# A change to a kernel

A Trainium2 kernel in Tile. Each change is traced through the code before it is run; then its result is given, and at the end why.

## The inputs

From the reference program:

~~~python
D_MODEL = 1024
BATCH = 1
SEQ = 512
DEPTH = 1
N_META = 16
EPS = 1e-6
D_HY = 512
HY_GROUPS = 8
HY_SHORT = 3
HY_EMB = 33
HY_BANDS = (HY_EMB - 1) // 2
HY_FFN = 64
HY_TARGET = 1e-2
HY_DECAY_HI = 0.3
HY_DECAY_LO = 1.5
D_RG = 1024
RG_HEADS = 8
RG_HEAD_DIM = D_RG // RG_HEADS
RG_CONV = 4
RG_C = 8.0
PEER_HEADS = 8
N_KEYS = 128
N_EXPERTS = N_KEYS * N_KEYS
D_KEY = 256
D_HALF = D_KEY // 2
PEER_TOPK = 16
PEER_CHUNK = 16
D_IN = 3 * D_HY + 2 * D_RG + 2 * D_MODEL
kernel_name = 'hybrid_hyena_rglru_peer_encoder'
~~~

The reference program's inputs, by name, type and shape:

~~~text
x: float32 [1, 512, 1024]
meta: float32 [16, 1024]
g_final: float32 [1024]
g_mix: float32 [1, 1024]
w_in: float32 [1, 1024, 5632]
b_gate: float32 [1, 2048]
hy_conv_w: float32 [1, 3, 1536]
hy_conv_b: float32 [1, 1536]
hy_w1: float32 [1, 33, 64]
hy_b1: float32 [1, 64]
hy_w2: float32 [1, 64, 64]
hy_b2: float32 [1, 64]
hy_w3: float32 [1, 64, 1024]
hy_b3: float32 [1, 1024]
hy_freq: float32 [1, 2, 64]
hy_skip: float32 [1, 512]
hy_out: float32 [1, 512, 1024]
rg_conv_w: float32 [1, 2, 4, 1024]
rg_conv_b: float32 [1, 2, 1024]
rg_gate_w: float32 [1, 2, 2, 8, 128, 128]
rg_gate_b: float32 [1, 2, 2, 1024]
rg_lambda: float32 [1, 2, 1024]
rg_out: float32 [1, 1024, 1024]
w_out: float32 [1, 1024, 1024]
g_ffn: float32 [1, 1024]
peer_wq: float32 [1, 1024, 2048]
peer_keys: float32 [1, 8, 2, 128, 128]
peer_u: float32 [1, 16384, 1024]
peer_v: float32 [1, 16384, 1024]
~~~

## The kernel

This version passes the check below. Parts that the changes do not touch are left out, as marked.

~~~python
import math
from contextlib import ExitStack
import numpy as np
import concourse.bass as bass
import concourse.tile as tile
from concourse import mybir
F32 = mybir.dt.float32
F16 = mybir.dt.float16
U32 = mybir.dt.uint32
AF = mybir.ActivationFunctionType
OP = mybir.AluOpType
AX = mybir.AxisListType
# ... lines 13 to 16 left out
META = 16
L = SEQ + META
HL = L // 2
EPS = 1e-6
D_HY = 512
FFN = 64
# ... lines 23 to 27 left out
NF = FN * FC
EC = 88
NCAND = 50
TG = 64
TD = SEQ - TG
CH = 16
NCH = TD // CH
S_N = 64.0
S_W = 2048.0
# ... lines 37 to 42 left out
S_XC = 32.0
S_RGW = 512.0
S_YR = 16.0
S_M = 32.0
S_KEY = 512.0
# ... lines 48 to 57 left out
class Kernel:
    def __init__(self, ctx, tc, a, out, dbg=None):
        self.ctx, self.tc, self.nc, self.a, self.out = ctx, tc, tc.nc, a, out
        self.dbg = dbg
        self.keep = ctx.enter_context(tc.tile_pool(name="keep", bufs=1))
        self.wp = ctx.enter_context(tc.tile_pool(name="wp", bufs=1))
# ... lines 64 to 69 left out
    def dump(self, name, ap):
        if self.dbg is not None and name in self.dbg:
            self.nc.sync.dma_start(self.dbg[name], ap)
    def split(self, hi, lo, src, s):
        self.nc.scalar.activation(hi, src, AF.Copy, scale=s)
        self.nc.vector.scalar_tensor_tensor(lo, src, s, hi, op0=OP.mult, op1=OP.subtract)
    def mm3(self, ps, lh, ll, rh, rl, first, last):
        mm = self.nc.tensor.matmul
        mm(ps, lh, rh, start=first, stop=False)
# ... lines 79 to 84 stand in the diff
            src, s, n, dst = self.jobs[self.nl]
            t = self.wp.tile([128, D], F32, name="wf", bufs=self.WF)
            self.nc.sync.dma_start(t[:, :n], src)
            self.loaded[self.nl] = t
            self.nl += 1
    def w_prep(self, upto):
        while self.nr <= min(upto, len(self.jobs) - 1):
            i = self.nr
            self.w_load(i)
            src, s, n, dst = self.jobs[i]
            t = self.loaded.pop(i)
            if dst is None:
                h = self.wp.tile([128, 2, D], F16, name="wh", bufs=self.WH)
                hi, lo = h[:, 0, :n], h[:, 1, :n]
                self.ready[i] = h
            else:
                hi, lo = dst()
                self.ready[i] = None
            self.split(hi, lo, t[:, :n], s)
            self.nr += 1
            self.w_load(i + self.WF)
    def w_get(self, i):
        self.w_prep(i + self.WH - 2)
        return self.ready.pop(i)
    def sumsq(self, pool, ps, x, n, c):
# ... lines 110 to 114 left out
        for h in range(halves):
            nc.tensor.matmul(ps[:, h, :w], self.ones, sq[:, h * w:(h + 1) * w], start=c == 0, stop=c == 7)
    def rsqrt_mean(self, pool, ps, n, y):
        nc = self.nc
        halves = 2 if n > 512 else 1
        ms = pool.tile([128, n], F32, name="ms")
        t = pool.tile([128, n], F32, name="rt")
# ... lines 122 to 131 stand in the diff
        for c in range(9):
            if c < 8:
                nt = pool.tile([128, n], F32, name="nt_" + g, tag=tag, bufs=2)
                nc.vector.scalar_tensor_tensor(nt, x(c), self.vec(g, c), rs, op0=OP.mult, op1=OP.mult)
                nc.scalar.activation(dst[:, 0, c, :], nt, AF.Copy, scale=S_N)
            if prev is not None:
# ... lines 138 to 143 left out
    def sin_args(self, pool, ps, bias, freq):
        nc = self.nc
        arg = pool.tile([FFN, L], F32, name="arg", tag="arg", bufs=2)
        kk = pool.tile([FFN, L], F32, name="kk", tag="arg", bufs=2)
        nc.vector.tensor_scalar(arg.rearrange("p (h w) -> p h w", h=2), ps, bias, freq, op0=OP.add, op1=OP.mult)
# ... lines 149 to 158 left out
    def filter_mlp(self, p, psum, layer, hs, h1, h2):
        nc = self.nc
        o = L
        lhs, rhs, dst = ((hs[:33, o:o + FFN], hs[:33, :L], h1), (hs[:FFN, o + FFN:o + 2 * FFN], h1, h2[:FFN, :]))[layer]
        b = o + 2 * FFN + layer
# ... lines 164 to 174 stand in the diff
        nc.vector.tensor_tensor(w3[:, D_HY:], wf, w3[:, D_HY:], OP.subtract)
        def mms(j):
            n = min(FC, L - j * FC)
            ps = psum.tile([128, 2, 512], F32, name="ps_k", tag="pg")
            for h in range(2):
                nc.tensor.matmul(ps[:n, h, :], h2[:, j * FC:j * FC + n], w3[:, h * D_HY:(h + 1) * D_HY],
                                 start=True, stop=True)
            return ps
        def taps(j, ps):
            n = min(FC, L - j * FC)
            for s in range(2):
                kp = p.tile([FC, D_HY], F32, name="kp", bufs=4)
                nc.vector.tensor_tensor(kp[:n], ps[:n, s, :], dec[:n, j, :], OP.mult)
                if j == 0 and s == 0:
                    kp0 = kp
                    continue
                if j == 0:
                    nc.vector.tensor_tensor(kp[0:1], kp[0:1], kp0[0:1], OP.add)
                    nc.vector.tensor_scalar(kp[0:1], kp[0:1], 0.5, None, op0=OP.mult)
                    nc.vector.tensor_copy(kp0[0:1], kp[0:1])
                    self.split(pq[:n, 0, 0, j, :], pq[:n, 0, 1, j, :], kp0[:n], S_K)
                self.split(pq[:n, s, 0, j, :], pq[:n, s, 1, j, :], kp[:n], S_K)
        prev = None
        for j in range(FN):
            ps = mms(j)
            if prev is not None:
                taps(*prev)
            prev = (j, ps)
            yield
        taps(*prev)
        yield
    def filter_dft(self, p, psum, hy, pq, kri):
        nc, a = self.nc, self.a
        kcs = []
        def load(f):
            if f < FN:
                kc = p.tile([FC, 2, 2, FN, FC], F16, name="kc", bufs=3)
                nc.sync.dma_start(kc, a["kdft"][f])
                kcs.append(kc)
        for f in range(2):
            load(f)
        yield
        for f in range(FN):
# ... lines 218 to 220 left out
            for s in range(2):
                for j in range(FN):
                    n = min(FC, L - j * FC)
                    self.mm3(ps[:FC, s, :], kc[:n, s, 0, j, :], kc[:n, s, 1, j, :],
                             pq[:n, s, 0, j, :], pq[:n, s, 1, j, :], j == 0, j == FN - 1)
            kr = hy.tile([FC, 2, D_HY], F32, name="kri", tag="kr", bufs=FN + 1)
            nc.scalar.activation(kr, ps[:FC], AF.Copy, scale=1.0 / (S_K * S_C))
            kri.append(kr)
            yield
    def flush_evac(self):
        if self.evac is not None:
            f, self.evac = self.evac, None
            f()
    def proj(self, psum, full, evac, bg=()):
        nc = self.nc
        w = self.w_get(self.wi)
        self.wi += 1
        ps = psum.tile([128, 2, 512], F32, name="ps_p", tag="pp")
        n = self.n
        for c in range(8):
            lh, ll = w[:, 0, c * 128:(c + 1) * 128], w[:, 1, c * 128:(c + 1) * 128]
            if full:
                for x, y in ((lh, 0), (lh, 1), (ll, 0)):
                    for h in range(2):
                        nc.tensor.matmul(ps[:, h, :HL], x, n[:, y, c, h * HL:(h + 1) * HL],
                                         start=(c == 0 and x is lh and y == 0), stop=(c == 7 and x is ll))
            else:
                self.mm3(ps[:, 0, :], lh, ll, n[:, 0, c, META:], n[:, 1, c, META:], c == 0, c == 7)
        self.flush_evac()
        self.evac = lambda: evac(ps)
        for g in bg:
            next(g, None)
    def front(self, xt, acc):
        nc, tc, a, keep = self.nc, self.tc, self.a, self.keep
        ctx = ExitStack()
        psum = ctx.enter_context(tc.tile_pool(name="psf", bufs=2, space=PSUM))
# ... lines 257 to 259 left out
        def add(src, s, n=D, dst=None):
            jobs.append((src, s, n, dst))
# ... lines 262 to 289 left out
        for i in range(4):
            jobs.append((a["wq"][i], S_W, D, None))
        for i in range(2):
            jobs.append((a["keys"][:, i * D:(i + 1) * D], S_KEY, D,
                         lambda i=i: (self.ksv[:, 0, i * D:(i + 1) * D], self.ksv[:, 1, i * D:(i + 1) * D])))
        for i in range(4, 16):
            jobs.append((a["wq"][i], S_W, D, None))
        self.u0 = len(jobs)
        for i in range(128):
            jobs.append((a["peer_u"][i], S_W, D, None))
        self.v0 = len(jobs)
        for i in range(128):
            jobs.append((a["peer_v"][i], S_V, D, None))
        self.vt = keep.tile([128, NVEC], F32, name="vt")
        self.ones = keep.tile([128, 128], F32, name="ones")
        nc.gpsimd.memset(self.ones, 1.0)
        n = fr.tile([128, 2, 8, L], F16, name="n", tag="n")
        self.n = n
        y_hy = fr.tile([128, 2, 4, SEQ], F16, name="y_hy")
        p2 = ctx.enter_context(ExitStack())
        hy = p2.enter_context(tc.tile_pool(name="hy", bufs=1))
# ... lines 311 to 320 stand in the diff
        nc.sync.dma_start(self.ident, a["ident"])
        for name, shape, dt in (("iota", [128, 128], F16), ("iof", [128, NCAND], F32), ("sel", [128, 2, 128], F32),
                                ("fold", [128, TG], F32)):
            t = keep.tile(shape, dt, name=name)
            nc.gpsimd.dma_start(t, a[name])
            setattr(self, name, t)
        h1 = fp.tile([FFN, L], F32, name="h1")
# ... lines 328 to 345 stand in the diff
        def conv3(ps, blk, dst, lo):
            pad = hy.tile([128, L + 2], F32, name="pad", bufs=2)
            nc.gpsimd.memset(pad[:, 0:1], 0.0)
            nc.gpsimd.memset(pad[:, L + 1:L + 2], 0.0)
            nc.scalar.activation(pad[:, 1:L + 1].rearrange("p (h w) -> p h w", h=2), ps[:, :, :HL], AF.Copy,
                                 scale=1.0 / (S_N * S_W))
            m = L - lo
            nc.scalar.activation(dst, pad[:, 1 + lo:1 + lo + m], AF.Identity, scale=self.vec('hy_conv_w', 12 + blk),
                                 bias=self.vec('hy_conv_b', blk))
# ... lines 355 to 361 stand in the diff
            def ev_v(ps, i=i, pair=pair):
                pair["v"] = hy.tile([128, L], F32, name="vv", bufs=2)
                conv3(ps, 8 + i, pair["v"], 0)
            def ev_x(ps, i=i, pair=pair):
                xx = hy.tile([128, L], F32, name="xx", bufs=2)
# ... lines 367 to 373 stand in the diff
        self.dump("u", u)
        for _ in bg:
# ... lines 376 to 399 stand in the diff
        p2.close()
        l3 = ctx.enter_context(tc.tile_pool(name="l3", bufs=1))
        rgw = l3.tile([128, 2, 32, 128], F16, name="rgw")
        p3["rgw"] = rgw
        y_rg = l3.tile([128, 2, 8, SEQ], F16, name="y_rg")
        with tc.tile_pool(name="ru", bufs=1, side="right") as ru:
            rgx = {}
            gts = [[], []]
            def ev_r(ps, h):
# ... lines 409 to 411 left out
                nc.scalar.activation(t[:, 3:L + 3].rearrange("p (h w) -> p h w", h=2), ps[:, :, :HL], AF.Copy,
                                     scale=1.0 / (S_N * S_W))
                rgx[h] = t
            def ev_g(ps, o):
                t = l3.tile([128, SEQ], F32, name="ga", bufs=8) if o < 8 else \
                    rx.tile([128, SEQ], F32, name="gb", tag="gg", bufs=8)
                nc.scalar.activation(t, ps[:, 0, :], AF.Tanh, scale=0.5 / (S_N * S_W), bias=self.hbg[:, o:o + 1])
                gts[o // 8].append(t)
            bg = self.rglru(ru, psum, rgx, gelus, rgw, y_rg)
            for i, (kind, o) in enumerate(seq):
                if i == 2:
# ... lines 423 to 429 stand in the diff
                    self.proj(psum, False, lambda ps, o=o: ev_g(ps, o), b)
            self.flush_evac()
            for _ in bg:
                pass
        self.dump("yrg", y_rg)
        mp = ctx.enter_context(tc.tile_pool(name="mp", bufs=1, side="right"))
        mg = fr.tile([128, 2, 8, SEQ], F16, name="mg", tag="n")
        for i in range(8):
# ... lines 438 to 453 left out
            self.split(mg[:, 0, i, :], mg[:, 1, i, :], ma, 0.5 * S_M / (S_W * S_YR))
        self.dump("mg", mg)
        pn = psum.tile([128, 2, 512], F32, name="ps_n2", tag="pg")
        for i in range(8):
# ... lines 458 to 465 left out
            nc.vector.scalar_tensor_tensor(acc[:, i, :], ps[:, 0, :], 1.0 / (S_M * S_W), xt[:, i, META:],
# ... lines 467 to 472 left out
    def small_params(self):
        nc, keep = self.nc, self.keep
        self.hbg = keep.tile([128, 16], F32, name="hbg")
# ... lines 476 to 502 stand in the diff
        nc.vector.tensor_tensor(s, s, num, OP.add)
        self.sp4 = t16("sp4")
        self.spn = t16("spn")
        nc.vector.tensor_scalar(self.sp4, s, 4.0, None, op0=OP.mult)
        nc.vector.tensor_scalar(self.spn, s, -4.0, None, op0=OP.mult)
    def hyena_conv(self, psum, hy, u, x0, kri, y_hy):
        nc, tc, a = self.nc, self.tc, self.a
        with tc.tile_pool(name="hc", bufs=1, side="right") as p:
            ud = p.tile([EC, 2, 2, 3, NF], F16, name="ud")
            nc.sync.dma_start(ud, a["udft"])
            iv = p.tile([FC, 2, 2, FN, HL], F16, name="iv")
            nc.sync.dma_start(iv, a["idft"])
            eo = p.tile([EC, 2, 2, 3, D_HY], F16, name="eo")
            fold = []
            for i in range(4):
# ... lines 518 to 520 left out
                fold.append(f)
            yield
            def tr(s, j):
# ... lines 524 to 527 left out
                return lambda: self.split(eo[:, s, 0, j, :], eo[:, s, 1, j, :], pt[:EC, 0, :], S_E)
            ri = []
            def fwd(f):
# ... lines 531 to 536 left out
                def post():
                    t = p.tile([FC, 4, D_HY], F32, name="yt", bufs=1)
# ... lines 539 to 546 left out
                    rf = hy.tile([FC, 2, 2, D_HY], F16, name="ri", tag="kr", bufs=FN + 1)
                    for s in range(2):
                        self.split(rf[:, s, 0, :], rf[:, s, 1, :], t[:, 2 * s, :], S_Y / (S_E * S_C))
                    ri.append(rf)
                return post
            sc = 1.0 / (S_Y * S_C * 2 * L)
            def inv(i):
# ... lines 554 to 559 left out
                def post():
                    ye = p.tile([128, HL], F32, name="ye", bufs=1)
                    yv = p.tile([128, SEQ], F32, name="yv", bufs=1)
                    nc.scalar.activation(ye, ps[:, 0, :HL], AF.Copy, scale=sc)
                    q = HL - META
# ... lines 565 to 567 left out
                    nc.vector.scalar_tensor_tensor(yv, u[:, i, META:], self.vec('hy_skip', i), yv,
                                                   op0=OP.mult, op1=OP.add)
                    nc.vector.tensor_tensor(yv, yv, x0[:, i, :], OP.mult)
                    self.split(y_hy[:, 0, i, :], y_hy[:, 1, i, :], yv, S_YH)
                return post
            post = None
            for k in range(6):
                nxt = tr(*divmod(k, 3))
                if post is not None:
                    post()
                post = nxt
                if k % 2 == 1:
                    yield
            post()
            post = None
            for f in range(FN):
                nxt = fwd(f)
                if post is not None:
                    post()
                post = nxt
                yield
            post()
            yield
            post = None
            for i in range(4):
                nxt = inv(i)
                if post is not None:
                    post()
                post = nxt
                yield
            post()
            yield
    def rglru(self, p, psum, rgx, gelus, rgw, y_rg):
        nc = self.nc
        units = [(h, d) for h in range(8) for d in range(2)]
        def conv(h, d):
            xc = p.tile([128, L], F32, name="xc", bufs=3)
            x = rgx[h]
            w0 = 32 * d
            def sh(j):
                o = 3 - j if d == 0 else 3 + j
                return x[:, o:o + L]
            nc.scalar.activation(xc, sh(0), AF.Identity, scale=self.vec('rg_conv_w', w0 + h),
                                 bias=self.vec('rg_conv_b', d * 8 + h))
            for j in (1, 2, 3):
                nc.vector.scalar_tensor_tensor(xc, sh(j), self.vec('rg_conv_w', w0 + j * 8 + h), xc,
                                               op0=OP.mult, op1=OP.add)
            return xc
        def gates(h, d, xs):
            out = []
            for g in range(2):
                ps = psum.tile([128, 2, 512], F32, name="ps_g", tag="pg")
                un = d * 16 + g * 8 + h
                lh, ll = rgw[:, 0, un, :], rgw[:, 1, un, :]
                for wi, (w, y) in enumerate(((lh, 0), (lh, 1), (ll, 0))):
                    for hf in range(2):
                        nc.tensor.matmul(ps[:, hf, :HL], w, xs[:, y, hf * HL:(hf + 1) * HL],
                                         start=wi == 0, stop=wi == 2)
                out.append(ps)
            return out
        def acts(h, d, ps):
            th = []
            for g in range(2):
                un = d * 16 + g * 8 + h
                t = p.tile([128, L], F32, name="th", bufs=3)
                nc.scalar.activation(t.rearrange("p (h w) -> p h w", h=2), ps[g][:, :, :HL], AF.Tanh,
                                     scale=0.5 / (S_XC * S_RGW), bias=self.hrb[:, un:un + 1])
                th.append(t)
            return th
        def unit(h, d, xc, th):
            dh = d * 8 + h
            av = p.tile([128, L], F32, name="av", bufs=5)
            tv = p.tile([128, L], F32, name="tv", bufs=5)
            ix = p.tile([128, L], F32, name="ix", bufs=5)
            nc.scalar.activation(av, th[0], AF.Exp, scale=self.spn[:, dh:dh + 1], bias=self.spn[:, dh:dh + 1])
            nc.scalar.activation(tv, th[0], AF.Tanh, scale=self.sp4[:, dh:dh + 1], bias=self.sp4[:, dh:dh + 1])
            nc.vector.scalar_tensor_tensor(ix, th[1], 1.0, xc, op0=OP.add, op1=OP.mult)
            a2 = p.tile([128, L], F32, name="a2", tag="th", bufs=3)
            nc.scalar.activation(a2, av, AF.Square)
            nc.vector.scalar_tensor_tensor(tv, a2, 1.0, tv, op0=OP.add, op1=OP.mult)
            return av, tv, ix
        def batch(h0, us):
            for n, (av, tv, ix) in enumerate(us):
                nc.scalar.activation(tv, tv, AF.Sqrt, scale=0.25)
                e = 0 if n % 2 == 0 else L - 1
                nc.gpsimd.memset(tv[:, e:e + 1], 0.5)
            out = []
            for k in range(2):
                hs = []
                for d in range(2):
                    av, tv, ix = us[2 * k + d]
                    nc.vector.tensor_tensor(ix, ix, tv, OP.mult)
                    hh = p.tile([128, L], F32, name="hh", bufs=3)
                    r = slice(None) if d == 0 else slice(L - 1, None, -1)
                    nc.vector.tensor_tensor_scan(hh[:, r], av[:, r], ix[:, r], 0.0, OP.mult, OP.add)
                    hs.append(hh)
                s = hs[0][:, META:]
                nc.vector.tensor_tensor(s, s, hs[1][:, META:], OP.add)
                nc.vector.tensor_tensor(s, s, gelus[h0 + k], OP.mult)
                yield
                self.split(y_rg[:, 0, h0 + k, :], y_rg[:, 1, h0 + k, :], s, S_YR)
        xc = {0: conv(*units[0])}
        yield
        gp = {}
        us = []
        bat = None
        for k in range(len(units) + 1):
            th = acts(*units[k - 1], gp.pop(k - 1)) if k else None
            if k < len(units):
                xs = p.tile([128, 2, L], F16, name="xs", bufs=2)
                self.split(xs[:, 0, :], xs[:, 1, :], xc[k], S_XC)
                gp[k] = gates(*units[k], xs)
            if k:
                us.append(unit(*units[k - 1], xc.pop(k - 1), th))
            if k + 1 < len(units):
                xc[k + 1] = conv(*units[k + 1])
            if bat is not None and next(bat, 0) == 0:
                bat = None
            if len(us) == 4:
                bat = batch(units[k - 4][0], us)
                us = []
            yield
        if bat is not None:
            for _ in bat:
                yield
    def pull(self, dve, act):
        b = self.bud
        b[0] = min(b[0], 0.0) + dve
        b[1] = min(b[1], 0.0) + act
        while min(b) > 0 and self.bgq:
# ... lines 698 to 703 stand in the diff
                b[1] -= a
    def peer(self, acc):
# ... lines 706 to 710 left out
        xp = ctx.enter_context(tc.tile_pool(name="xp", bufs=1))
        self.xp = xp
        ks = xp.tile([128, 2, 16, 128], F16, name="ks")
        self.ksv = ks.rearrange("p s u j -> p s (u j)")
        w0, u0, v0 = self.w0, self.u0, self.v0
        x2 = xp.tile([128, 2, 8, SEQ], F16, name="x2")
        self.x2 = x2
        sctx = ctx.enter_context(ExitStack())
        psum = sctx.enter_context(tc.tile_pool(name="pss", bufs=1, space=PSUM))
        rctx = ctx.enter_context(ExitStack())
        sp = rctx.enter_context(tc.tile_pool(name="sp", bufs=1, side="right"))
        self.norm_apply(sp, "eq", lambda c: acc[:, c, :], 'g_ffn', self.rs2, x2, SEQ)
        self.dump("x2", x2)
        tv = xp.tile([128, 4, 16, TOPK], F32, name="tv")
        ti = xp.tile([128, 4, 16, TOPK], U32, name="ti")
        iota, iof, sel, fold = self.iota, self.iof, self.sel, self.fold
# ... lines 727 to 729 left out
        def scores(h):
            t = qp.tile([128, 2, 4, 128], F32, name="sc", bufs=4)
            for pr in range(2):
                ps = psum.tile([128, 512], F32, name="ps_s", tag="t", bufs=2)
                hp = 2 * h + pr
                for tt in range(4):
                    ts = slice(tt * 128, (tt + 1) * 128)
                    self.mm3(ps[:, ts], q[hp][:, 0, ts], q[hp][:, 1, ts], ks[:, 0, hp, :], ks[:, 1, hp, :],
                             True, True)
                nc.scalar.activation(t[:, pr], ps.rearrange("p (a b) -> p a b", a=4), AF.Copy,
                                     scale=1.0 / (S_N * S_KEY))
            return t
        def half_topk(h, t):
            for pr in range(2):
                for tt in (3, 0, 1, 2):
                    hp = 2 * h + pr
                    self.top16(qp, t[:, pr, tt, :], tv[:, tt, hp, :], ti[:, tt, hp, :], 128)
                    yield 1.3
        q = {}
        self.bud = [0.0, 0.0]
        for i in range(16):
# ... lines 751 to 755 left out
            if i == 3:
                self.w_prep(w0 + 6)
            if i % 2 == 1 and i >= 3:
                h = i // 2 - 1
                self.bgq.append(half_topk(h, scores(h)))
            q[i] = qp.tile([128, 2, SEQ], F16, name="q", bufs=4)
            self.split(q[i][:, 0, :], q[i][:, 1, :], ps, 1.0 / S_W)
# ... lines 763 to 772 left out
        self.gidx = None
# ... lines 774 to 776 left out
        vp = None
        gin, sin, pt = {}, {}, {}
        def gload(b):
            if b < 16:
                gin[b] = vp.tile([128, NCH, 8, CH], F32, name="gin", bufs=2)
                nc.sync.dma_start(gin[b], gd[:, :, 8 * b:8 * b + 8, :].rearrange("c p e t -> p c e t"))
        def sload(b):
            if b < 64:
                sin[b] = vp.tile([128, 2, TD], F32, name="sin", bufs=4)
                nc.sync.dma_start(sin[b], sd[b])
        def pprep(e):
# ... lines 788 to 793 left out
            f = vp.tile([128, TD], F32, name="pf", bufs=2)
# ... lines 795 to 797 left out
            pt[e] = vp.tile([128, 2, TD], F16, name="pt", bufs=4)
# ... lines 799 to 801 left out
        def gelu(e, ps):
            if e % 2 == 0:
                gs[0] = xp.tile([128, 2, TD], F32, name="gs", bufs=3)
            nc.scalar.activation(gs[0][:, e % 2, :], ps[:, :TD], AF.Gelu_apprx_tanh, scale=1.0 / (S_N * S_W))
            if e % 2 == 1:
                self.dq.append((sd[e // 2], gs[0]))
        prev, credit = None, 0.0
        def spill():
            while self.dq:
                nc.sync.dma_start(*self.dq.pop(0))
        for e in range(128):
# ... lines 813 to 821 left out
            self.pull(*self.PACE)
            credit = min(credit + self.GRATE, 1.0)
            if credit >= 1.0 and self.gidx is not None and self.gq:
# ... lines 825 to 827 left out
            if vp is None and (route not in self.bgq or e == self.ROUTED):
# ... lines 829 to 832 left out
                vp = ctx.enter_context(tc.tile_pool(name="vp", bufs=1, side="right"))
                e0 = e
                print("ROUTED AT", e)
                for b in range(3):
# ... lines 837 to 843 stand in the diff
        spill()
        sctx.close()
# ... lines 846 to 848 left out
        rate = (2 * TG + 5 - self.gsteps) / 118
        for e in range(128):
            pprep(e + 2)
            w = self.w_get(v0 + e)
            pp = pt.pop(e)
# ... lines 854 to 864 left out
                                     skip_group_check=True)
        for c in range(8):
# ... lines 867 to 875 stand in the diff
    GB = 4
    def gstep(self):
        self.gsteps += 1
        if next(self.gq[0], None) is None:
            self.gq.pop(0)
    def gather(self, table, j):
        r = self.xp.tile([128, D], F32, name="rows", bufs=self.GB)
        self.nc.gpsimd.indirect_dma_start(out=r, out_offset=None, in_=table,
                                          in_offset=bass.IndirectOffsetOnAxis(ap=self.gidx[:, j:j + 1], axis=0))
# ... lines 885 to 891 stand in the diff
        ps = psum.tile([128, 512], F32, name="ps_gi", tag="t", bufs=2)
        for k, src in enumerate((ef, w)):
# ... lines 894 to 911 stand in the diff
        yield 2.0
        junk = self.xp.tile([128, D], F32, name="junk", tag="acc2")
        for j in range(TG):
            if j + self.GB - 1 < TG:
                rows.append(self.gather(self.a["peer_un"], j + self.GB - 1))
            nc.vector.scalar_tensor_tensor(junk, rows.pop(0), 1.0, self.xn, op0=OP.mult, op1=OP.mult,
                                           accum_out=self.dots[:, j:j + 1])
            yield 1.15
        nc.scalar.activation(self.dots, self.dots, AF.Gelu_apprx_tanh, scale=1.0 / S_N)
        nc.vector.tensor_tensor(self.dots, self.dots, self.gg2, OP.mult)
        yield 0.1
    def gather_v(self):
        nc = self.nc
        self.acc2 = self.xp.tile([128, D], F32, name="acc2", tag="acc2")
        tab = self.a["peer_v"].rearrange("e p d -> (e p) d")
        rows = [self.gather(tab, j) for j in range(self.GB - 1)]
        for j in range(TG):
            if j + self.GB - 1 < TG:
                rows.append(self.gather(tab, j + self.GB - 1))
            r = rows.pop(0)
# ... lines 932 to 936 left out
            yield 1.15
# ... lines 938 to 945 left out
    def routing(self, p, psum, tv, ti, iota, iof, sel, gd):
        nc = self.nc
        eT = {}
        def select(tt):
            idx = p.tile([128, 16, TOPK], F32, name="idx")
            nc.vector.tensor_copy(idx, ti[:, tt])
# ... lines 952 to 954 left out
            py = p.tile([128, 8, NCAND], F32, name="py")
            tvv = tv[:, tt].rearrange("p (h r) k -> p h r k", r=2)
            yield 0.6
            for src, dst in ((tvv, cd), (idv, py)):
# ... lines 959 to 966 left out
                yield 1.0
            cv = p.tile([128, 8, TOPK], F32, name="cv")
            ci = p.tile([128, 8, TOPK], U32, name="ci")
            for h in range(8):
                self.top16(p, cd[:, h, :], cv[:, h, :], ci[:, h, :], NCAND)
                yield 0.9
            cif = p.tile([128, 8, TOPK], F32, name="cif")
            nc.vector.tensor_copy(cif, ci)
            ef = p.tile([128, 128], F32, name="ef")
            efv = ef.rearrange("p (h k) -> p h k", h=8)
            for h in range(8):
# ... lines 978 to 981 left out
                yield 0.95
                nc.vector.tensor_tensor(eq, eq, py[:, h, None, :].to_broadcast(shp), OP.mult)
                yield 1.0
                nc.vector.tensor_reduce(efv[:, h, :], eq, AX.X, OP.add)
                yield 1.0
            e12 = p.tile([128, 2, 128], F32, name="e12")
            nc.vector.tensor_scalar(e12[:, 0, :], ef, 1.0 / 128, -63.5 / 128, op0=OP.mult, op1=OP.add)
            nc.vector.tensor_scalar(e12[:, 0, :], e12[:, 0, :], MAGIC, -MAGIC, op0=OP.add, op1=OP.add)
            nc.vector.scalar_tensor_tensor(e12[:, 1, :], e12[:, 0, :], -128.0, ef, op0=OP.mult, op1=OP.add)
            t = p.tile([128, 8, TOPK], F32, name="sm_t")
            w = p.tile([128, 8, TOPK], F32, name="sm_w")
            z = p.tile([128, 8], F32, name="sm_z")
# ... lines 994 to 1000 stand in the diff
            nc.vector.tensor_tensor(w, w, t, OP.mult)
# ... lines 1002 to 1008 stand in the diff
            nc.tensor.transpose(pt[:, 256:384], w.rearrange("p h k -> p (h k)"), self.ident)
            et = p.tile([128, 4, 128], F32, name="et", bufs=2)
            gh = p.tile([128, 128], F16, name="gh", bufs=2)
            nc.scalar.activation(et[:, 0:2, :], pt[:, 0:256].rearrange("p (a b) -> p a b", a=2), AF.Copy)
            nc.scalar.activation(gh, pt[:, 256:384], AF.Copy, scale=S_G)
            nc.vector.tensor_copy(et[:, 2, :], gh)
            nc.vector.scalar_tensor_tensor(et[:, 3, :], pt[:, 256:384], S_G, gh, op0=OP.mult, op1=OP.subtract)
# ... lines 1016 to 1022 stand in the diff
        pend = []
        evac = []
        late = []
        st = {}
        def flush():
            if evac:
                evac.pop(0)()
            if not pend:
                return
            b, oh = pend.pop(0)
            ps = psum.tile([128, 4, 128], F32, name="ps_gt", tag="gt", bufs=3)
            for k in range(4):
                nc.tensor.matmul(ps[:, k, :], oh[:, k, 0, :], oh[:, k, 1, :], start=True, stop=False)
                nc.tensor.matmul(ps[:, k, :], oh[:, k, 0, :], oh[:, k, 2, :], start=False, stop=True)
            def ev():
                c, o = divmod(4 * b, CH)
                if o == 0:
                    st[c] = p.tile([128, 128, CH], F32, name="stg", bufs=3)
                nc.scalar.activation(st[c][:, :, o:o + 4].rearrange("p e t -> p t e"), ps, AF.Copy, scale=S_P / S_G)
# ... lines 1042 to 1053 stand in the diff
                    for s in range(2):
                        nc.scalar.activation(o2[:, k, 1 + s, :], b1, AF.Copy, scale=et2[:, 2 + s, t:t + 1])
                if self.NB:
# ... lines 1057 to 1063 stand in the diff
                    if k < self.NB:
                        nc.vector.tensor_scalar(b1, iota, et[:, 0, t:t + 1], None, op0=OP.is_equal)
                        late.append((oh, k, b1, et, t))
                        continue
                    nc.vector.scalar_tensor_tensor(oh[:, k, 1:3, :], iota[:, None, :].to_broadcast([128, 2, 128]),
# ... lines 1069 to 1081 stand in the diff
            for v in x:
                yield v
                c += r
                while c >= 1.0 and y is not None:
                    w = next(y, None)
                    if w is None:
                        y = None
                    else:
                        yield w
                    c -= 1.0
            if y is not None:
# ... lines 1093 to 1101 stand in the diff
                nc.scalar.activation(o2[:, k, 1 + s, :], b1, AF.Copy, scale=et2[:, 2 + s, t:t + 1])
        while pend or evac:
            flush()
            yield 0.1, 0.4
    def final(self, acc):
        nc, tc = self.nc, self.tc
        with tc.tile_pool(name="psn", bufs=1, space=PSUM) as psum, tc.tile_pool(name="fin", bufs=1) as p:
# ... lines 1109 to 1117 left out
def build(tc, a, out, dbg=None, stop=None):
    with ExitStack() as ctx:
        k = Kernel(ctx, tc, a, out, dbg)
        ctx.enter_context(tc.manual_schedule())
        xt = k.keep.tile([128, 8, L], F32, name="xt")
        acc = xt[:, :, META:]
        k.front(xt, acc)
# ... lines 1125 to 1132 left out
def constants():
# ... lines 1134 to 1161 left out
    zt = np.zeros((FFN + 1, L), np.float32)
# ... lines 1163 to 1165 left out
    dec = np.zeros((NF, D_HY), np.float32)
# ... lines 1167 to 1169 left out
    sel = np.zeros((128, 2, 128), np.float32)
# ... lines 1171 to 1224 left out
~~~

## The check

Each version is built for the chip and then run in the instruction-level simulator with its race detector on. The run must end, and the outputs must be finite and agree with the reference within bounds. A version can fail by a data race, a semaphore race, a deadlock, NaN or inf, wrong values, a read of memory that it has not written, or a refusal by the build. The simulator fills memory that was never written with NaN and refuses most reads of bytes that still belong to an earlier tile. Tile gives a tile its slot at its first write; tiles of one tag take their slots in the order in which the code first writes them, while other ready work may be reordered; a deadlock over slots is found when the kernel is built.

## Change 1, to the kernel above

~~~diff
--- before.py
+++ after.py
@@ -79,6 +79,7 @@
         mm(ps, lh, rl, start=False, stop=False)
         mm(ps, ll, rh, start=False, stop=last)
     WF = 3
+    RGP = 0.8
     WH = 4
     def w_load(self, upto):
         while self.nl <= min(upto, len(self.jobs) - 1):
@@ -122,10 +123,9 @@
         msv = ms.rearrange("p (h w) -> p h w", h=halves)
         nc.vector.tensor_scalar(msv, ps[:, :halves, :n // halves], 1.0 / D, EPS, op0=OP.mult, op1=OP.add)
         nc.scalar.activation(y, ms, AF.Abs_reciprocal_sqrt)
-        nc.vector.tensor_tensor(t, ms, y, OP.mult)
+        nc.vector.scalar_tensor_tensor(t, ms, -0.5, y, op0=OP.mult, op1=OP.mult)
         nc.vector.tensor_tensor(t, t, y, OP.mult)
-        nc.vector.tensor_scalar(t, t, -0.5, 1.5, op0=OP.mult, op1=OP.add)
-        nc.vector.tensor_tensor(y, y, t, OP.mult)
+        nc.vector.scalar_tensor_tensor(y, t, 1.5, y, op0=OP.add, op1=OP.mult)
     def norm_apply(self, pool, tag, x, g, rs, dst, n):
         nc = self.nc
         prev = None
@@ -164,11 +164,12 @@
         ps = psum.tile([128, 2, 512], F32, name="ps_f", tag="pg")
         for h in range(2):
             nc.tensor.matmul(ps[:FFN, h, :HL], lhs, rhs[:, h * HL:(h + 1) * HL], start=True, stop=True)
+        yield
         arg = self.sin_args(p, ps[:FFN, :, :HL], hs[:FFN, b:b + 1], hs[:FFN, b + 2:b + 3])
+        yield
         nc.scalar.activation(dst, arg, AF.Sin)
-    def filter_taps(self, p, psum, hs, h2, pq, dec):
+    def filter_taps(self, p, psum, w3, h2, pq, dec):
         nc, a = self.nc, self.a
-        w3 = hs[:, L + 2 * FFN + 4:]
         wf = p.tile([FFN + 1, D_HY], F32, name="w3f")
         nc.vector.tensor_copy(wf, w3[:, :D_HY])
         nc.vector.tensor_tensor(w3[:, :D_HY], wf, w3[:, D_HY:], OP.add)
@@ -311,10 +312,10 @@
         kri = []
         pf = ctx.enter_context(ExitStack())
         fp = pf.enter_context(tc.tile_pool(name="filt", bufs=1, side="right"))
-        hs = fp.tile([FFN + 1, L + 2 * FFN + 4 + 2 * D_HY], F32, name="hs")
-        nc.sync.dma_start(hs, a["hy_small"])
-        nc.sync.dma_start(xt[:, 0:4, :], a["ht"][:, 0:4, :])
-        nc.sync.dma_start(xt[:, 4:8, :], a["ht"][:, 4:8, :])
+        hs = fp.tile([FFN + 1, L + 2 * FFN + 4], F32, name="hs")
+        nc.sync.dma_start(hs, a["hy_small"][:, :L + 2 * FFN + 4])
+        for c in range(0, 8, 2):
+            nc.sync.dma_start(xt[:, c:c + 2, :], a["ht"][:, c:c + 2, :])
         nc.sync.dma_start(self.vt, a["vecs"])
         self.w_load(2)
         self.ident = keep.tile([128, 128], F32, name="ident")
@@ -328,18 +329,26 @@
         h2 = fp.tile([FFN + 1, L], F32, name="h2")
         pq = fp.tile([FC, 2, 2, FN, D_HY], F16, name="pq")
         dec = fp.tile([FC, FN, D_HY], F32, name="dec")
+        w3 = fp.tile([FFN + 1, 2 * D_HY], F32, name="w3")
+        nc.sync.dma_start(w3, a["hy_small"][:, L + 2 * FFN + 4:])
         nc.sync.dma_start(dec, a["dec"])
         nc.gpsimd.memset(h2[FFN:FFN + 1, :], 1.0)
-        self.filter_mlp(fp, psum, 0, hs, h1, h2)
+        mlp = [self.filter_mlp(fp, psum, i, hs, h1, h2) for i in range(2)]
+        next(mlp[0])
+        next(mlp[0])
         with tc.tile_pool(name="nrm", bufs=1, side="right") as np_:
             pn = psum.tile([128, 2, 512], F32, name="ps_n", tag="pp")
             for c in range(8):
                 self.sumsq(np_, pn, xt[:, c, :], L, c)
-            self.filter_mlp(fp, psum, 1, hs, h1, h2)
-            self.w_prep(1)
+            self.w_prep(0)
             rs = np_.tile([128, L], F32, name="rs")
             self.rsqrt_mean(np_, pn, L, rs)
+            next(mlp[0], None)
+            next(mlp[1])
             self.norm_apply(np_, "nt", lambda c: xt[:, c, :], 'g_mix', rs, n, L)
+            self.w_prep(1)
+            for _ in mlp[1]:
+                pass
         self.dump("n", n)
         self.wi = 0
         u = hy.tile([128, 4, L], F32, name="u")
@@ -355,7 +364,7 @@
             for j in (0, 2):
                 nc.vector.scalar_tensor_tensor(dst, pad[:, j + lo:j + lo + m], self.vec('hy_conv_w', 12 * j + blk), dst,
                                                op0=OP.mult, op1=OP.add)
-        bg = self.filter_taps(fp, psum, hs, h2, pq, dec)
+        bg = self.filter_taps(fp, psum, w3, h2, pq, dec)
         dft = self.filter_dft(fp, psum, hy, pq, kri)
         for i in range(4):
             pair = {}
@@ -367,7 +376,7 @@
                 conv3(ps, 4 + i, xx, 0)
                 nc.vector.tensor_tensor(u[:, i, :], pair["v"], xx, OP.mult)
             self.proj(psum, True, ev_v, (bg,) if i else ())
-            self.proj(psum, True, ev_x, (bg,))
+            self.proj(psum, True, ev_x, (bg,) if i else ())
             if i == 1:
                 next(dft)
         self.flush_evac()
@@ -376,24 +385,25 @@
             pass
         for _ in dft:
             pass
-        self.small_params()
         pf.close()
         rx = ctx.enter_context(tc.tile_pool(name="rx", bufs=1, side="right"))
         xctx = ctx.enter_context(ExitStack())
         x0 = xctx.enter_context(tc.tile_pool(name="x0p", bufs=1, side="right")).tile([128, 4, SEQ], F32, name="x0")
+        sp = self.small_params()
         bg = self.hyena_conv(psum, hy, u, x0, kri, y_hy)
-        next(bg)
         for i in range(4):
-            self.proj(psum, True, lambda ps, i=i: conv3(ps, i, x0[:, i, :], META), (bg,))
+            self.proj(psum, True, lambda ps, i=i: conv3(ps, i, x0[:, i, :], META), (bg, sp))
         gelus = []
         def ev_gelu(ps):
             t = rx.tile([128, SEQ], F32, name="gg", bufs=8)
             nc.scalar.activation(t, ps[:, 0, :], AF.Gelu_apprx_tanh, scale=1.0 / (S_N * S_W))
             gelus.append(t)
         for i in range(8):
-            self.proj(psum, False, ev_gelu, (bg,))
+            self.proj(psum, False, ev_gelu, (bg, sp))
         self.flush_evac()
         for _ in bg:
+            pass
+        for _ in sp:
             pass
         self.dump("yhy", y_hy)
         xctx.close()
@@ -423,7 +433,7 @@
                     self.w_prep(rgw_job)
                 if i == 3:
                     self.wi += 4
-                b = (bg,) if i else ()
+                b = (bg,) if i and int(i * self.RGP) > int((i - 1) * self.RGP) else ()
                 if kind == "r":
                     self.proj(psum, True, lambda ps, o=o: ev_r(ps, o), b)
                 else:
@@ -476,27 +486,33 @@
         nc.vector.tensor_scalar(self.hbg, self.vec('b_gate', 0, 16), 0.5, None, op0=OP.mult)
         self.hrb = keep.tile([128, 32], F32, name="hrb")
         nc.vector.tensor_scalar(self.hrb, self.vec('rg_gate_b', 0, 32), 0.5, None, op0=OP.mult)
+        yield
         lam = self.vec('rg_lambda', 0, 16)
         def t16(name):
             return keep.tile([128, 16], F32, name=name)
         ab, th, num, den, z, z2, s = (t16("sp%d" % i) for i in range(7))
         nc.vector.tensor_scalar(ab, lam, -1.0, None, op0=OP.mult)
         nc.vector.tensor_tensor(ab, ab, lam, OP.max)
+        yield
         nc.scalar.activation(th, ab, AF.Tanh, scale=1.0 / 16)
         nc.vector.tensor_scalar(num, th, -1.0, 1.0, op0=OP.mult, op1=OP.add)
         nc.vector.tensor_scalar(den, th, 1.0, None, op0=OP.add)
         nc.vector.reciprocal(den, den)
+        yield
         nc.vector.tensor_tensor(z, num, den, OP.mult)
         for _ in range(3):
             nc.vector.tensor_tensor(z, z, z, OP.mult)
         nc.vector.tensor_scalar(den, z, 2.0, None, op0=OP.add)
         nc.vector.reciprocal(den, den)
+        yield
         nc.vector.tensor_tensor(z, z, den, OP.mult)
         nc.vector.tensor_tensor(z2, z, z, OP.mult)
         nc.vector.tensor_scalar(s, z2, 1.0 / 17, 1.0 / 15, op0=OP.mult, op1=OP.add)
         for k in (13, 11, 9, 7, 5, 3, 1):
             nc.vector.tensor_tensor(s, s, z2, OP.mult)
             nc.vector.tensor_scalar(s, s, 1.0 / k, None, op0=OP.add)
+            if k % 4 == 1:
+                yield
         nc.vector.tensor_tensor(s, s, z, OP.mult)
         nc.vector.tensor_scalar(s, s, 2.0, None, op0=OP.mult)
         nc.vector.tensor_scalar(num, lam, -1.0, 0.0, op0=OP.mult, op1=OP.max)
@@ -698,6 +714,8 @@
             c = next(self.bgq[0], None)
             if c is None:
                 self.bgq.pop(0)
+            elif c == 0:
+                break
             else:
                 d, a = c if isinstance(c, tuple) else (c, 0.0)
                 b[0] -= d
@@ -837,7 +855,7 @@
                     sload(b)
             elif vp is not None and e == e0 + 1:
                 gload(0)
-            elif vp is not None and e == e0 + 3:
+            elif vp is not None and e == e0 + self.VLAG:
                 pprep(0)
                 pprep(1)
         gelu(127, prev)
@@ -867,9 +885,11 @@
             nc.vector.scalar_tensor_tensor(acc[:, c, :], ob[c], 1.0 / (S_P * S_V), acc[:, c, :],
                                            op0=OP.mult, op1=OP.add)
         ctx.close()
-    PACE = (3.5, 3.4)
-    ROUTED = 122
+    PACE = (3.8, 3.8)
+    ROUTED = 121
+    VLAG = 4
     NA = 4
+    NZ = 2
     NB = 0
     GRATE = 0.45
     LAG = 4
@@ -885,7 +905,6 @@
         return r
     def gather_setup(self, psum, sel, ef, w):
         nc, xp = self.nc, self.xp
-        self.gidx = xp.tile([128, TG], U32, name="gidx")
         self.gg2 = xp.tile([128, TG], F32, name="gg2")
         self.dots = xp.tile([128, TG], F32, name="dots")
         self.xn = xp.tile([128, D], F32, name="xn")
@@ -894,18 +913,24 @@
             for s in range(2):
                 nc.tensor.matmul(ps[:, 64 * k:64 * k + 64], sel[:, s, :], src[:, 64 * s:64 * s + 64],
                                  start=s == 0, stop=s == 1)
-        nc.vector.tensor_copy(self.gidx, ps[:, 0:64])
+        yield 0
+        gidx = xp.tile([128, TG], U32, name="gidx")
+        nc.vector.tensor_copy(gidx, ps[:, 0:64])
         nc.vector.tensor_copy(self.gg2, ps[:, 64:128])
         xg = xp.tile([128, 8, 2, TG], F32, name="xg", tag="acc2")
         x2 = self.x2
         for s in range(2):
             nc.vector.tensor_tensor(xg[:, :, s, :], x2[:, 0, :, TD:], x2[:, 1, :, TD:], OP.add)
+            yield 0.9
         for b in range(2):
             pt = psum.tile([128, 512], F32, name="ps_xn", tag="t", bufs=2)
             for c in range(4):
                 nc.tensor.transpose(pt[:, c * 128:(c + 1) * 128], xg[:, 4 * b + c].rearrange("p s t -> p (s t)"),
                                     self.ident)
+            yield 0
             nc.scalar.activation(self.xn[:, 512 * b:512 * b + 512], pt, AF.Copy)
+            yield 0.1, 0.7
+        self.gidx = gidx
     def gather_u(self):
         nc = self.nc
         rows = [self.gather(self.a["peer_un"], j) for j in range(self.GB - 1)]
@@ -994,7 +1019,8 @@
             sh = [128, 8, TOPK]
             nc.vector.tensor_tensor(t, cv, cv[:, :, 0:1].to_broadcast(sh), OP.subtract)
             nc.scalar.activation(t, t, AF.Tanh, scale=-0.5)
-            yield 0.8
+            yield 1.4
+            yield 0
             nc.vector.tensor_scalar(w, t, -1.0, 1.0, op0=OP.mult, op1=OP.add)
             nc.vector.tensor_scalar(t, t, 1.0, None, op0=OP.add)
             nc.vector.reciprocal(t, t)
@@ -1002,7 +1028,8 @@
             nc.vector.tensor_reduce(z, w, AX.X, OP.add)
             nc.vector.reciprocal(z, z)
             nc.vector.tensor_tensor(w, w, z[:, :, None].to_broadcast(sh), OP.mult)
-            yield 2.2
+            yield 2.4
+            yield 0
             pt = psum.tile([128, 512], F32, name="ps_r", tag="t", bufs=2)
             nc.tensor.transpose(pt[:, 0:128], e12[:, 0, :], self.ident)
             nc.tensor.transpose(pt[:, 128:256], e12[:, 1, :], self.ident)
@@ -1016,7 +1043,8 @@
             eT[tt] = et
             if tt == 3:
                 yield 0.5
-                self.gather_setup(psum, sel, ef, w.rearrange("p h k -> p (h k)"))
+                yield 0
+                yield from self.gather_setup(psum, sel, ef, w.rearrange("p h k -> p (h k)"))
             if self.dbg is not None and "et" in self.dbg:
                 nc.sync.dma_start(self.dbg["et"][tt], et)
             yield 0.5
@@ -1042,12 +1070,12 @@
                 if o == CH - 4:
                     self.dq.append((gd[c].rearrange("p e t -> p (e t)"), st.pop(c).rearrange("p e t -> p (e t)")))
             evac.append(ev)
-        def tokens(tt):
+        def tokens(tt, na=self.NA):
             et = eT[tt]
             t0, n = TOK[tt]
             for b in range(n // 4):
                 oh = p.tile([128, 4, 3, 128], F16, name="oh", bufs=self.LAG + 2)
-                if self.NA:
+                if na:
                     ab = p.tile([128, self.NA, 128], F16, name="ab", bufs=2)
                 while late:
                     o2, k, b1, et2, t = late.pop(0)
@@ -1057,7 +1085,7 @@
                     b1 = p.tile([128, 128], F16, name="b1", bufs=2)
                 for k in range(4):
                     t = 4 * b + k
-                    if k >= self.NA:
+                    if k >= na:
                         nc.vector.tensor_scalar(oh[:, k, 0, :], iota, et[:, 1, t:t + 1], None, op0=OP.is_equal)
                     else:
                         nc.scalar.activation(ab[:, k, :], iota, AF.Abs, scale=-1.0, bias=et[:, 1, t:t + 1])
@@ -1069,13 +1097,13 @@
                                                    et[:, 0, t:t + 1],
                                                    et[:, 2:4, t:t + 1].to_broadcast([128, 2, 128]),
                                                    op0=OP.is_equal, op1=OP.mult)
-                if self.NA:
-                    nc.scalar.activation(oh[:, :self.NA, 0, :], ab, AF.Relu, scale=-1.0, bias=self.ones[:, 0:1])
+                if na:
+                    nc.scalar.activation(oh[:, :na, 0, :], ab[:, :na, :], AF.Relu, scale=-1.0, bias=self.ones[:, 0:1])
                 pend.append((t0 // 4 + b, oh))
                 if len(pend) > self.LAG:
                     flush()
-                yield (0.45 * (4 - self.NB) + 0.2 * self.NB + 0.17 * (4 - self.NA),
-                       0.4 + 0.6 * self.NB + (0.2 + 0.36 * self.NA if self.NA else 0.0))
+                yield (0.45 * (4 - self.NB) + 0.2 * self.NB + 0.17 * (4 - na),
+                       0.75 + 0.6 * self.NB + (0.07 + 0.4 * na if na else 0.0))
         TOK = {0: (0, 128), 1: (128, 128), 2: (256, 128), 3: (384, TD - 384)}
         def both(x, y, r):
             c = 0.0
@@ -1093,9 +1121,9 @@
                 yield from y
         yield from select(3)
         yield from both(tokens(3), select(0), 2.4)
-        yield from both(tokens(0), select(1), 1.2)
-        yield from both(tokens(1), select(2), 1.2)
-        yield from tokens(2)
+        yield from both(tokens(0), select(1), 1.0)
+        yield from both(tokens(1), select(2), 1.0)
+        yield from tokens(2, self.NZ)
         while late:
             o2, k, b1, et2, t = late.pop(0)
             for s in range(2):
~~~

### Trace

1. The hunks in order.
- `RGP = 0.8` is a new constant.
- `rsqrt_mean` folds four DVE operations into three on `t`, `ms`, `y`.
- `filter_mlp` becomes a generator with two yields, holding `ps_f` (tag "pg") and `arg`.
- `filter_taps` takes `w3` instead of `hs`. `hs` shrinks to L+2*FFN+4 columns, and `w3` is a new tile in "filt" with its own DMA.
- `xt` loads in four DMAs, not two.
- The MLP steps and `w_prep` calls are interleaved with the norm.
- The first `ev_x` has no background step.
- `small_params` becomes generator `sp`, created after `pf.close()`. The preliminary `next(bg)` of `hyena_conv` is dropped.
- `rglru` is stepped on about four of five projections.
- `pull` breaks on a yielded 0.
- `VLAG`, `PACE` and `ROUTED` change. `NZ = 2` is new.
- `gather_setup` becomes a generator and publishes `self.gidx` at its end.
- `select` yields zeros.
- `tokens` takes `na`.

2. Is the new Newton step the same function? `t = (ms * -0.5) * y`, then `t * y` gives -0.5·ms·y². `(t + 1.5) * y` is y(1.5 - 0.5·ms·y²), the old result. `t` and `y` are aliased elementwise with equal access patterns. All three operands are SBUF tiles starting at partition 0, so they share a quadrant. Values hold.

3. MLP generator, layer 0. The first `next(mlp[0])` issues the matmuls into `ps_f`. The second runs `sin_args`. `next(mlp[0], None)` then runs `nc.scalar.activation(dst, arg, AF.Sin)` into `h1` and ends. Only after that does `next(mlp[1])` issue matmuls that read `h1`. `for _ in mlp[1]` runs its `sin_args` and Sin, writing `h2[:FFN]`. Is anything reading `h2` earlier? `filter_taps` is not stepped until i == 1 of the projection loop, so no.
Slots: "arg" has bufs=2 and holds `arg` and `kk`. Layer 1 takes them after layer 0's Sin has been written. "pg" holds at most one live `ps_f` plus one released, while the norm accumulates in "pp". No cycle of slots follows.

4. Columns of `hs`. `b + 2` for layer 1 is L + 2*FFN + 3, the last column of a tile of L + 2*FFN + 4. The layer 1 weights end at L + 2*FFN. `w3` is `[FFN+1, 2*D_HY]`, loaded from the remaining columns of `hy_small`, and is first read by `tensor_copy(wf, w3[:, :D_HY])`. Who writes it? `nc.sync.dma_start(w3, ...)`, issued before; the dependency is on the tile itself. The old slice had the same 65 rows and 1024 columns. The space in "filt" is the same apart from padding.

5. `xt` chunks: c = 0, 2, 4, 6 cover channels 0 to 7 of both sides. `w_prep(0)` converts job 0 and then loads job 3 into the slot job 0 has just been read from. `w_prep(1)` comes before `proj` takes job 0. Job order is untouched.

6. Background in the first loop. `filter_taps` now gets six steps (i = 1, 2, 3, two each), and whatever is left is drained by `for _ in bg: pass`. `next(dft)` at i == 1 only loads `kc` tiles. The transform that reads `pq` starts in the later `for _ in dft`, after the drain. `pq` is therefore complete before its first matmul.

7. `small_params` as a generator. It has four early yields and then k = 13, 9, 5, 1, which makes eight. Twelve projections carry `sp`, which finishes it before `for _ in sp`. Readers of `hbg` (`ev_g`) and of `hrb`, `sp4`, `spn` (`rglru`) all come after that drain. One doubt: `t16("sp4")` shares its name with `z` (index 4) in a bufs=1 pool. `z` is last read in `tensor_tensor(s, s, z)`, before the first write of `self.sp4`, and splitting by yields does not move either. Its vector reads use `vt`, loaded long before.

8. `hyena_conv` starts one step later. The "hc" pool opens inside the first projection's background, above "rx" and "x0p" on the right, and closes when the generator is exhausted, before `xctx.close()`. `x0[:, 3, :]` is written when projection 4 flushes. `inv`'s post reads `x0` only after the preamble, three transpose steps and FN forward steps, each one step later than before. So every `x0` reader still follows its writer.

9. `rglru` pacing. i = 1: int(0.8) = 0 against 0, no step. i = 2: 1 > 0, step, conv of unit 0 reads `rgx[0]`, flushed at i = 1. i = 3: 2 > 1, step, gates read `rgw`, prepared at i == 2. i = 4: 3 > 2. i = 5: 4 > 3. i = 6: int(4.8) = 4, skip. The consumer can only be later than before, so no key of `rgx` or `gelus` can be missing. A slower consumer could, however, hold more `rgx` tiles. The `bufs` of that tile and `seq` are in left-out lines, so this place stays open. "ga" and "gb" have eight buffers for eight tiles each. "pg" is used only by the generator here: `acts(k-1)` reads both tiles before `gates(k)` allocates.

10. `pull` and zeros. A tuple such as `(0.1, 0.4)` is not equal to 0, so only a bare zero breaks. `both` tests `w is None`, so a zero is passed on rather than ending `y`. Each break leaves the generator in the queue and the next pull resumes it, so there is no endless loop in `pull`.

11. `gather_setup`. `ps_gi` (tag "t", bufs=2) is filled, `yield 0`, then copied to `gidx` and `gg2`. One "t" tile is held across a yield, and likewise `ps_xn` between the transposes and the copy to `xn`. Other printed "t" users are `scores`, before the route, and `ps_r`, within the same generator chain. `tokens` uses "gt". The main loop's own tag is in left-out lines.
Could a gather run on a half-made state? The loop tests `self.gidx is not None`, and `self.gidx = gidx` stands after both `xn` halves, `gg2` and `dots`. `xg` in tag "acc2" is read by the last transpose before `junk` is first written in `gather_u`. `ef` and `w` are read by the matmuls before the first yield, ahead of `select(0)` reusing their slots.

12. `tokens(2, self.NZ)`, na = 2. k = 0, 1 write `ab[:, k, :]` on ScalarE, and Relu reads `ab[:, :na, :]` into `oh[:, :2, 0, :]`. k = 2, 3 satisfy `k >= na` and write `oh[:, k, 0, :]` with `is_equal`. All four one-hots are written, and no unwritten part of `ab` is read. With na = 4 the shapes are the old ones. The compare uses a float32 `[P, 1]` scalar holding an exact integer, so it gives the same one-hot as 1 - |i - x| clipped at 0.

13. End of the U loop. ROUTED = 121 gives `e0 + self.VLAG` = 125 at the latest, within 127, so `pprep(0)` and `pprep(1)` always run. `gload(0)` comes at e0+1, before them. The drain at ROUTED is left out. By the printed costs the route needs roughly 370 units of VectorE time and 250 of ScalarE time, plus leftover top-k, against 121 × 3.8 ≈ 460, about the old margin.

14. Weighing. No printed line gives a fault. The riskiest new access is the gather state spread over yields, closed by `self.gidx = gidx` at the end of `gather_setup`. The riskiest unseen matter is the slot count of `rgx` under the slower pace, which would show as a deadlock at build. The forecast is a pass.

Verdict before the run: it passes the check (chance of passing: 87 in 100).

### Result

The version deadlocked.

~~~text
DeadlockException: Deadlock detected!
Tile gb_3526 (needed by I-3527, InstActivation from kernel.py::428) is waiting for a slot of tag 'gg' of pool 'rx' (bufs=8); all of that tag's slots are held by gb_3134, gb_3203, gb_3270, gb_3353, gb_3430, gb_3462, gg_1763, gg_1805.
Tile wf_3579 (needed by I-3580, InstDMACopy from kernel.py::88) is waiting for a slot of tag 'wf' (without tag= or offset=, a tile's tag is its name) of pool 'wp' (bufs=3); all of that tag's slots are held by wf_3403, wf_3435, wf_3499.
Tile ps_hy_3581 (needed by I-3582, InstMatmult from kernel.py::78) is waiting for a slot of tag 'pp' of pool 'psf' (bufs=2); all of that tag's slots are held by ps_p_3437, ps_p_3501.
If the tiles on a line above must be live at the same time, raise bufs= for their tag or give some of them another tag.
  line 1248, in kernel: with tile.TileContext(nc) as tc:
~~~

## Trying a fix

Step 9 of the trace gives "gb" eight buffers of its own, but `ev_g` takes them with `tag="gg"` in "rx", already filled by the eight `gelus`. The message shows six `gb` and two `gg` tiles holding that tag. Counted from `rglru`, `gelus[6]` is read in generator step 19 and `gelus[7]` in step 20. The tile numbers place `gb_3526` in the flush after `ps_p_3501`, so it likely evacuates projection i = 22 of a last i = 23. `RGP = 0.8` has by then made int(17.6) = 17 steps, so the read that frees its slot stands later in the program. The "wf" and "pp" lines follow from the stalled evacuation. A repair by the pacing alone needs 19 steps by i = 22 and 20 by i = 23. Raising `RGP` supplies both, keeps skipped steps and takes no more SBUF.

~~~diff
--- before.py
+++ after.py
@@ -80,5 +80,5 @@
         mm(ps, ll, rh, start=False, stop=last)
     WF = 3
-    RGP = 0.8
+    RGP = 0.9
     WH = 4
     def w_load(self, upto):
~~~

With 0.9 the counts are int(19.8) = 19 and int(20.7) = 20, so each of the last two `gb` tiles comes after the read that frees its slot. At every i there are at least as many steps as with 0.8 and no more than in the passing kernel, so inputs stay ready and earlier slots free no later. The margin is zero steps, and a fault in the later generator yields could have been hidden. A pass is likely. Chance of passing: 85 in 100.

The patched version passed the check.

The pass confirms that the deadlock is gone with `RGP = 0.9`; the patched version was not run on a chip. It cures the fault and adds no order beyond the earlier steps: after i = 1 to 23 the generator has made 20 steps, not 18. It gives up two of the five skipped steps. No run tested any other hunk alone, and the forecast's zero margin holds. The line that builds `seq` is left out: that its last index is 23 is inferred from eight tiles each for the `rgx`, `ga` and `gb` evacuations, and the step counts rest on it.

## Why change 1 failed

The rule that decides the case comes from the check's description: a tile takes its slot at its first write, and tiles of one tag are first written in the order of the code. A first write waits for ever when the read that frees its slot itself waits for work queued behind that write. Here the read of `gelus[6]` needs the ScalarE `Sqrt` of its `batch`, which the code places after the stalled `gb` activation on the same engine. That ScalarE keeps this code order under `tc.manual_schedule()` is inferred from the deadlock and the pass. Before the change, `b = (bg,) if i else ()` called the generator 23 times by the last projection, and the last `gelus` read needs 20 calls.

On a chip. The build stops while the instructions are being ordered, so no program exists and nothing reaches a chip.

The trace in hindsight. Step 9 went wrong: "“ga” and “gb” have eight buffers for eight tiles each." That holds for `ga`, but `gb` shares its buffers with other tiles. The tag was assumed to be the tile's name.

The step had correctly seen that a slower consumer holds tiles longer, but it applied this only to `rgx`, and it ran the pacing only to i = 6. Carried to i = 23 the count falls short of the last `gelus` read whatever the order of `seq`, and `ev_g`, `ev_gelu` and `rglru` are all printed.

Step 14 repeated the error in saying that no printed line gives a fault.

To carry over. When a change slows a background generator that releases slots, list every tile of the pool that shares those slots by `tag=`, or by name where no `tag=` is given. Then, for each foreground allocation from them, count the generator steps completed before it against the step that makes the release it needs.
